# A change to a kernel

A Trainium2 kernel in Tile. Each change is traced through the code before it is run; then its result is given, and at the end why.

## The inputs

From the reference program:

~~~python
D_MODEL = 1024
BATCH = 1
SEQ = 512
DEPTH = 2
GRID_W = 64
CTX_LEN = 256
HEAD_DIM = 64
NA_HEADS = 8
NA_WIDTH = NA_HEADS * HEAD_DIM
WIN_R = 8
WIN_C = 16
GQA_Q_HEADS = 8
GQA_KV_HEADS = 2
GQA_GROUP = GQA_Q_HEADS // GQA_KV_HEADS
GQA_WIDTH = GQA_Q_HEADS * HEAD_DIM
GQA_KV_WIDTH = GQA_KV_HEADS * HEAD_DIM
Q_BLOCK = 128
ROPE_THETA = 10000.0
ROT_AXIS = HEAD_DIM // 2
EPS = 1e-6
SPLIT_SIZES = (NA_WIDTH, NA_WIDTH, GQA_KV_WIDTH, GQA_KV_WIDTH,
               NA_WIDTH, GQA_WIDTH, NA_WIDTH, GQA_WIDTH, D_MODEL, D_MODEL)
KV_COLS = 2 * NA_WIDTH + 2 * GQA_KV_WIDTH
IN_COLS = sum(SPLIT_SIZES)
kernel_name = "hybrid_na_gqa_prefix_dit"
_drawn_inputs = setup_inputs
def setup_inputs(seed: int = 0) -> dict:
    key = jax.random.key(seed)
    ks = jax.random.split(key, 16)
    f32 = jnp.float32
    nrm = lambda k, shape, s: jax.random.normal(k, shape, f32) * s
    return {
        "x": nrm(ks[0], (BATCH, SEQ, D_MODEL), 1.0),
        "c": nrm(ks[1], (BATCH, D_MODEL), 1.0),
        "ctx": nrm(ks[2], (BATCH, CTX_LEN, D_MODEL), 1.0),
        "c_ctx": nrm(ks[3], (D_MODEL,), 1.0),
        "w_ada": nrm(ks[4], (DEPTH, D_MODEL, 3 * D_MODEL), D_MODEL ** -0.5),
        "b_ada": nrm(ks[5], (DEPTH, 3 * D_MODEL), 0.02),
        "norm_g": 1.0 + nrm(ks[6], (DEPTH, D_MODEL), 0.05),
        "w_in": nrm(ks[7], (DEPTH, D_MODEL, IN_COLS), D_MODEL ** -0.5),
        "q_norm_a": 1.0 + nrm(ks[8], (DEPTH, HEAD_DIM), 0.05),
        "k_norm_a": 1.0 + nrm(ks[9], (DEPTH, HEAD_DIM), 0.05),
        "q_norm_b": 1.0 + nrm(ks[10], (DEPTH, HEAD_DIM), 0.05),
        "k_norm_b": 1.0 + nrm(ks[11], (DEPTH, HEAD_DIM), 0.05),
        "rpb": nrm(ks[12], (DEPTH, NA_HEADS, 2 * WIN_R - 1, 2 * WIN_C - 1), 0.1),
        "w_o_a": nrm(ks[13], (DEPTH, NA_WIDTH, D_MODEL), NA_WIDTH ** -0.5),
        "w_o_b": nrm(ks[14], (DEPTH, GQA_WIDTH, D_MODEL), GQA_WIDTH ** -0.5),
        "w_out": nrm(ks[15], (DEPTH, D_MODEL, D_MODEL), D_MODEL ** -0.5),
    }
def setup_inputs(seed=0):
    import zlib
    import numpy as np
    out = dict(_drawn_inputs(seed))
    spreads = {}
    factors = {'b_ada': 3.645,
     'norm_g': 3.98,
     'q_norm_a': 8.0,
     'k_norm_a': 8.0,
     'q_norm_b': 8.0,
     'k_norm_b': 8.0,
     'rpb': 8.0}
    for name, (base, spread) in spreads.items():
        noise = np.random.default_rng([zlib.crc32(name.encode()), seed]).standard_normal(out[name].shape)
        drawn = base * np.exp(spread * noise) if base else spread * noise
        out[name] = __import__('jax').numpy.asarray(drawn.astype(out[name].dtype))
    for name, factor in factors.items():
        out[name] = (out[name] * factor).astype(out[name].dtype)
    return out
~~~

## The kernel

This version passes the check below. Parts that the changes do not touch are left out, as marked.

~~~python
from contextlib import ExitStack
import concourse.bass as bass
import concourse.tile as tile
from concourse import mybir
from concourse._compat import with_exitstack
F32 = mybir.dt.float32
F32R = mybir.dt.float32r
BF16 = mybir.dt.bfloat16
F16 = mybir.dt.float16
AF = mybir.ActivationFunctionType
ALU = mybir.AluOpType
AX = mybir.AxisListType.X
DM = 1024
# ... lines 14 to 16 left out
HD = 64
GRID_W = 64
ROWS = 8
KT = DM // 128
# ... lines 21 to 36 left out
ON_ACT, ON_POOL, ON_SP = mybir.EngineType.Activation, mybir.EngineType.Pool, mybir.EngineType.SP
# ... lines 38 to 44 left out
C_AK, C_AV, C_BKV, C_AQ, C_BQ, C_AZ, C_BZ, C_GA, C_GB = (
# ... lines 46 to 50 left out
class Parts:
    def __init__(self, pool, own):
        self.pool, self.own = pool, own
    def tile(self, shape, dtype, tag, name, bufs):
        if tag in self.own:
            return self.own[tag]
        return self.pool.tile(shape, dtype, tag=tag, name=name, bufs=bufs)
@with_exitstack
def hybrid_kernel(es: ExitStack, tc, x, ctx, cvec, w_ada, w_ada0, small, gvec, w_in, w_o_a, w_o_b, w_out,
                  bias_int, bias_edge, rope, ident_d, out):
    nc = tc.nc
    V, S, G, T = nc.vector, nc.scalar, nc.gpsimd, nc.tensor
    cp = es.enter_context(tc.tile_pool(name="cp", bufs=1))
    bigp = es.enter_context(tc.tile_pool(name="bigp", bufs=9))
    wp = es.enter_context(tc.tile_pool(name="wp", bufs=8))
    sp = es.enter_context(tc.tile_pool(name="sp", bufs=3))
    ztp = es.enter_context(tc.tile_pool(name="ztp", bufs=2))
    drp = es.enter_context(tc.tile_pool(name="drp", bufs=1, space=bass.MemoryType.DRAM))
    uid = [0]
    def nm(s):
        uid[0] += 1
        return f"{s}_{uid[0]}"
    def big(name):
        return bigp.tile([128, 3072], F32, tag="big", name=nm(name))
    pm = {}
    def ps_pool(stack, kind, bufs, cols):
        pool = tc.tile_pool(name=nm("ps" + kind), bufs=bufs, space=bass.MemoryType.PSUM, reuse_waits="tile")
# ... lines 78 to 88 left out
        for kind, (bufs, cols) in kinds.items():
# ... lines 90 to 116 left out
    hx0 = [[big("hx") for _ in range(2)] for _ in range(2)]
    yT = [big("yT") for _ in range(2)]
    xts0, xe0 = [], []
    npool = es_n.enter_context(tc.tile_pool(name="nrm", bufs=2, reuse_waits="tile"))
    def load_x(t):
        xe = npool.tile([128, DM + 1], F32, tag="x", name=nm("x"), bufs=XB)
        G.memset(xe[:, DM:DM + 1], (DM * EPS) ** 0.5)
# ... lines 124 to 132 left out
    def ada_load(k):
        w = (npool.tile([128, 2048], F32, tag="rawx", name=nm("rawx"), bufs=RX) if k % 2 == 0
             else big("rawy")[:, 0:2048])
        nc.sync.dma_start(w, w_ada0[k])
        ada_w[k] = w
    def raw_tile():
        return wp.tile([128, 512], F32, tag="raw", name=nm("raw"), bufs=3)
    def load_raw(k):
        raw0.append(raw_tile())
        nc.sync.dma_start(raw0[k], w_in[0][128 * k:128 * k + 128, C_AK:C_AK + 512])
# ... lines 143 to 147 left out
            load_x(2 * k + 3)
    ada_load(3)
    ehalf = cp.tile([128, 32], F32, name="ehalf")
    G.memset(ehalf[:, 0:24], -0.5)
    cth = stp.tile([16, 128], F32, name="cth")
    csl = stp.tile([16, 128], F32, name="csl")
    asum = cp.tile([128, 24, 2, 2], F32, name="asum")
    scol = stp.tile([128, 8, 32], F32, name="scol")
    gcol = cp.tile([128, 68], F32, name="gcol")
    bsc = cp.tile([128, 2, 8], F32, name="bsc")
    g32 = cp.tile([128, 2, 8], F32, name="g32")
    zero = stp.tile([128, 256], F32, name="zero")
    V.memset(zero, 0.0)
    S.activation(cth, zero[0:16, 0:128], AF.Tanh)
    V.memset(scol, 0.0)
    def wake(n, cols):
        pt = psw(512, "t")
        for i in range(n):
            T.matmul(pt[:, :cols], zero[:, 0:128], zero[:, :cols], start=True, stop=True)
    def tanh():
        S.activation(cth, crow, AF.Tanh, scale=0.5)
    def silu():
        V.scalar_tensor_tensor(csl, cth, 1.0, crow, ALU.add, ALU.mult)
        V.tensor_scalar(csl, csl, 0.5, None, ALU.mult)
    def silu_b():
        pt = psw(16, "t")
        T.transpose(pt, csl, ident[0:16, 0:16])
        V.tensor_copy(scol[:, :, 0:2], pt.rearrange("p (v k) -> p k v", v=2))
    def constants():
        pt = psw(68, "t")
        T.transpose(pt, stg, ident[0:68, 0:68])
        V.tensor_copy(gcol, pt)
        V.tensor_scalar(bsc, gcol[:, 0:32].rearrange("p (l a k) -> p l a k", l=2, a=2)[:, :, 1, :], 1.0, None, ALU.add)
        V.tensor_scalar(g32, gcol[:, 32:48].rearrange("p (l k) -> p l k", l=2), 32.0, None, ALU.mult)
    modc = cp.tile([128, 2, 2, 16], F32, name="modc")
# ... lines 183 to 199 stand in the diff
        m = modc[:, 1].rearrange("p a b -> p (a b)")
        t = pool.tile([128, 32], F32, tag="mabs", name=nm("mabs"), bufs=1)
        s_h = pool.tile([128, 4], F32, tag="s_h", name=nm("s_h"), bufs=1)
        S.activation(t, m, AF.Abs, accum_out=s_h[:, 2:3])
        shrink(s_h[:, 2:3], s_h, s_h[0:1, 3:4], 1.0)
        V.tensor_scalar(m, m, s_h[:, 0:1], None, ALU.mult)
        V.tensor_tensor(dq[:, 0:1], s_h[:, 1:2], s_w[:, 1:2], ALU.mult)
        V.tensor_tensor(dq[:, 2:3], s_h[:, 0:1], s_w[:, 0:1], ALU.mult)
        V.tensor_scalar(dq[:, 1:2], dq[:, 0:1], 0.5, None, ALU.mult)
    def mod_finish(l, sums, k0, k1):
        n = k1 - k0
        sh, sc = modc[:, l, :, k0:k1], modc[:, l, :, 8 + k0:8 + k1]
        row = lambda a: a.unsqueeze(1).to_broadcast([128, 2, n])
        V.tensor_tensor(sh, sums[:, 0].rearrange("p k v -> p v k"), row(gcol[:, 16 * l + k0:16 * l + k1]), ALU.add)
        if n == 1:
            V.scalar_tensor_tensor(sc, sums[:, 1].rearrange("p k v -> p v k"), bsc[:, l, k0:k1],
                                   row(g32[:, l, k0:k1]), ALU.add, ALU.mult)
        else:
            V.tensor_tensor(sc, sums[:, 1].rearrange("p k v -> p v k"), row(bsc[:, l, k0:k1]), ALU.add)
            V.tensor_tensor(sc, sc, row(g32[:, l, k0:k1]), ALU.mult)
    ada_row = []
    def ada_part(q):
        k0, k1 = PARTS[q]
        m = k1 - k0
        pt = psw(256 * m, "t")
        ws = [(ada_w[k].rearrange("p (i n) -> p i n", n=256 * m), i) for k in range(k0, k1) for i in range(8 // m)]
        for i, (w, c) in enumerate(ws):
            j = i % 4
            T.matmul(pt[32 * j:32 * j + 32], scol[:, i, :], w[:, c, :], start=i < 4, stop=i > 3)
        def rest():
            row = npool.tile([128, 512], F32, tag="row", name=nm("row"), bufs=1)
            S.copy(row[:, :256 * m], pt)
            ada_row.append(row)
        return rest
    def ada_turn(q):
# ... lines 235 to 240 left out
        def rest():
            sums = npool.tile([128, 2, 2, 2], F32, tag="sums", name=nm("sums"))
            V.tensor_reduce(sums.rearrange("p a f v -> p (a f) v") if m == 2 else sums[:, :, 0],
                            pt.rearrange("p (f j v) -> p f v j", f=2 * m, j=4)[:, :, 0:2, :], AX, ALU.add)
            mod_finish(0, sums[:, :, 0:m], k0, k1)
        return rest
    def ada_steps(l, tiles, halves, nv, pool, queue=None):
        cb = {}
        def load(h):
            cb[h] = pool.tile([128, 2, 512], F32, tag="cb", name=nm("cb"), bufs=1)
            for v in range(nv):
                src = cd[8 * v + 4 * h:8 * v + 4 * h + 4].rearrange("k p -> (k p)").unsqueeze(0)
                nc.sync.dma_start(cb[h][:, v, :], src.to_broadcast([128, 512]))
# ... lines 254 to 256 left out
        def dot(h, i, v):
# ... lines 258 to 261 left out
            behind(ON_DVE, lambda: V.tensor_tensor_reduce(o, w, cb[h][:, v, :], 1.0, 0.0, ALU.mult, ALU.add,
                                                          asum[:, i, h, v:v + 1]))
        res = []
        for h in halves:
            res += [lambda h=h: load(h)] + [lambda h=h, i=i, v=v: dot(h, i, v) for i in tiles for v in range(nv)]
# ... lines 267 to 284 left out
    def make_hx(l, t, xt, hx, pool):
        full = pool.tile([128, 8, 128], F32, tag="full", name=nm("full"), bufs=1)
        ss = sp.tile([128, 1], F32, tag="ss1", name=nm("ss1"))
        S.activation(full.rearrange("p a b -> p (a b)"), xt, AF.Square, accum_out=ss)
        G.tensor_scalar(ss, ss, DM * EPS, None, ALU.add)
        G.tensor_tensor(ss, ss, ehalf[:, 0:1], ALU.pow)
        y = pool.tile([128, DM], F32, tag="y", name=nm("y"), bufs=2)
        V.tensor_scalar(y, xt, ss, None, ALU.mult)
        hp["late"] += [lambda h=h: turn_hx(l, t, y, h, hx, pool) for h in range(2)]
# ... lines 294 to 301 left out
            S.activation(full[:, k, :], pt[:, 128 * k:128 * k + 128], AF.Identity,
                         bias=modc[:, l, v, kk:kk + 1], scale=modc[:, l, v, 8 + kk:9 + kk])
        hi, lo = [a[:, 4 * h:4 * h + 4, 128 * t:128 * t + 128] for a in hx]
        V.tensor_copy(hi, full)
        V.tensor_tensor(lo, full, hi, ALU.subtract)
    def start_ss(t):
        junk = npool.tile([128, DM + 1], F32, tag="junk", name=nm("junk"), bufs=1)
        ss = npool.tile([128, 1], F32, tag="ss0", name=nm("ss0"), bufs=XB)
        S.activation(junk, xe0[t], AF.Square, accum_out=ss)
        def scale(h):
            V.tensor_scalar(xts0[t][:, 512 * h:512 * h + 512], xts0[t][:, 512 * h:512 * h + 512], ss, None, ALU.mult)
        def rest():
            G.tensor_tensor(ss, ss, ehalf[:, 0:1], ALU.pow)
            scale(0)
            return lambda: scale(1)
        return rest
    def start_turn(t, h):
        pt = psw(512, "t")
        for k in range(4):
            T.transpose(pt[:, 128 * k:128 * k + 128], xts0[t][:, 512 * h + 128 * k:512 * h + 128 * k + 128], ident)
        return lambda copy: copy(yT[h].rearrange("p (k n) -> p k n", k=4)[:, :, 128 * t:128 * t + 128],
                                 pt.rearrange("p (k n) -> p k n", k=4))
    def start_mod(k, n0, n1, eng=None):
        d = yT[k // 4].rearrange("p (k n) -> p k n", k=4)[:, k % 4, :]
        hi, lo = hx_k(hx0, 0, k), hx_k(hx0, 1, k)
        for v, (c0, c1) in enumerate(((n0, min(n1, 512)), (max(n0, 512), n1))):
            if c0 < c1:
                V.tensor_scalar(d[:, c0:c1], d[:, c0:c1], modc[:, 0, v, 8 + k:9 + k], modc[:, 0, v, k:k + 1],
                                ALU.mult, ALU.add)
        S.copy(R(hi[:, n0:n1]), d[:, n0:n1])
        return lambda e: e.tensor_tensor(R(lo[:, n0:n1]), d[:, n0:n1], hi[:, n0:n1], ALU.subtract)
    def split_hi(raw):
        hi = wp.tile([128, 512], F32R, tag="whi", name=nm("whi"), bufs=8)
        S.copy(hi, raw)
        return hi
    def split_lo(raw, hi, eng):
# ... lines 338 to 347 stand in the diff
        else:
            G.tensor_scalar(raw, raw, s_w[:, 0:1], None, ALU.mult)
            G.tensor_tensor(lo, raw, hi, ALU.subtract)
        return hi, lo
    def load_w(src, col0, n, nk, lo_eng, k0=0, own=None, bufs=8, scaled=False):
# ... lines 353 to 359 stand in the diff
                continue
            hi = pool.tile([128, 512], F32R, tag="whi" + x, name=nm("whi"), bufs=bufs)
            S.copy(hi[:, :n], raw[:, :n])
            lo = pool.tile([128, 512], F32R, tag="wlo" + x, name=nm("wlo"), bufs=bufs)
            e = lo_eng(k)
            e.tensor_tensor(lo[:, :n], raw[:, :n], F(hi[:, :n]), ALU.subtract)
            res.append((hi, lo))
        return res
# ... lines 368 to 374 stand in the diff
                hi, lo = split_scaled(raw, wp, "", 8, lo_eng(i))
                res += [(hi[:, c:c + 256], lo[:, c:c + 256]) for c in (0, 256)]
                continue
            hi = wp.tile([128, 512], F32R, tag="whi", name=nm("whi"), bufs=8)
            S.copy(hi, raw)
            lo = wp.tile([128, 512], F32R, tag="wlo", name=nm("wlo"), bufs=8)
            lo_eng(i).tensor_tensor(lo, raw, F(hi), ALU.subtract)
# ... lines 382 to 387 stand in the diff
        return hx[part][k // 4].rearrange("p (k n) -> p k n", k=4)[:, k % 4, :]
    def mm3(ps, lhs, rhs, first, last):
        T.matmul(ps, lhs[0], rhs[0], start=first, stop=False)
        T.matmul(ps, lhs[0], rhs[1], start=False, stop=False)
        T.matmul(ps, lhs[1], rhs[0], start=False, stop=last)
    def tok_mm(ps, w, n, a, t, k0, k1):
        for k in range(k0, k1):
            hi, lo = a(0, k), a(1, k)
            mm3(ps, (hi[:, 128 * t:128 * t + 128], lo[:, 128 * t:128 * t + 128]),
                (w[k][0][:, :n], w[k][1][:, :n]), k == 0, k == KT - 1)
    def tok_proj(w, n, a, t, evac):
        ps = psw(n)
        tok_mm(ps, w, n, a, t, 0, KT)
        evac(t, ps)
        turn_late(hp["lag"])
    def chan_proj(w, f, a, n0, n1, evac, late=0):
        ps = psw(n1 - n0)
        nk = len(w)
        wh = lambda k, i: w[k][i][:, 128 * f:128 * f + 128]
        act = lambda k, i: a(i, k)[:, n0:n1]
        for k in range(late):
            T.matmul(ps, wh(k, 0), act(k, 0), start=k == 0, stop=False)
            T.matmul(ps, wh(k, 1), act(k, 0), start=False, stop=False)
        for k in range(late):
            T.matmul(ps, wh(k, 0), act(k, 1), start=False, stop=False)
        for k in range(late, nk):
            mm3(ps, (wh(k, 0), wh(k, 1)), (act(k, 0), act(k, 1)), k == 0, k == nk - 1)
        evac(f, n0, n1, ps)
    hp = {"late": [], "lag": 0}
    def latest(engine, n):
        return [i.name for i in nc.cur_bb.bb.instructions if i.engine == engine][-n:]
    def behind(engine, fn, after=None):
        n = len(nc.cur_bb.bb.instructions)
        after = latest(engine, 1) if after is None else after
        fn()
        for i in nc.cur_bb.bb.instructions[n:]:
            if i.engine == engine:
                for last in after:
                    tc.add_manual_dep(i, last, mybir.DependencyInfo(
                        mybir.DependencyClass.NoSync, mybir.DependencyReason.DATA), reason="program order")
                after = [i.name]
    def turn_late(n):
        while len(hp["late"]) > n:
            behind(ON_PE, hp["late"].pop(0))
    def run(fill, n):
        for _ in range(min(n, len(fill))):
            fill.pop(0)()
    def open_heads(stack, name, bufs):
        hp["p"] = stack.enter_context(tc.tile_pool(name=name, bufs=bufs, reuse_waits="tile"))
        hp["sq"] = [hp["p"].tile([128, 8, HD + 1], F32, name=nm("sq"), bufs=1) for _ in range(2)]
        for sq in hp["sq"]:
            V.memset(sq[:, :, HD:HD + 1], HD * EPS)
    def set_eps():
        for sq in hp["sq"]:
            V.tensor_scalar(sq[:, :, HD:HD + 1], dq[:, 2:3].unsqueeze(1).to_broadcast([128, 8, 1]), dq[:, 2:3],
                            HD * EPS, ALU.mult, ALU.mult)
    def head_ss(ps, nh, ss):
        sq = hp["sq"][0]
        hp["sq"].reverse()
        S.activation(sq[:, :nh, 0:HD], ps.rearrange("p (h d) -> p h d", d=HD), AF.Square)
        V.tensor_reduce(ss, sq[:, :nh], AX, ALU.add)
    def head_pow(ss, n):
        G.tensor_tensor(ss, ss, ehalf[:, :n], ALU.pow)
# ... lines 451 to 459 left out
    def to_channels(*a):
        hp["late"].append(lambda: turn(*a))
# ... lines 462 to 481 left out
    def evac_na(dst, perm, g, bufs=2, copy=None):
        def f(t, ps):
            y = hp["p"].tile([128, 512], F32, tag="y", name=nm("y"), bufs=bufs)
# ... lines 485 to 491 left out
    def size(v, junk, mx):
        S.activation(junk, v, AF.Abs)
# ... lines 494 to 505 left out
    def rope_heads(npair, ps, rs, ta, tb, dst, t):
        nh, n = 2 * npair, 128 * npair
        y = hp["p"].tile([128, 512], F32, tag="ry", name=nm("ry"), bufs=2)
        mul_heads(y[:, :n], ps, rs, nh)
        r = hp["p"].tile([128, n], F32, tag=f"rr{npair}", name=nm("rr"), bufs=4 if npair == 1 else 3)
# ... lines 511 to 513 left out
        if tb is not None:
            G.tensor_tensor(yv, yv, tb.unsqueeze(1).to_broadcast([128, nh, 64]), ALU.mult)
# ... lines 516 to 519 left out
    def layer(l, hx, nxt, start):
        first = l == 0
# ... lines 522 to 525 left out
        W = w_in[l]
# ... lines 527 to 537 left out
        def fill_chunks(col0, dst, spill, silu, eng):
            def evac(f, n0, n1, ps):
# ... lines 540 to 546 left out
                if spill is not None:
                    (nc.sync if not first else G if silu else S).dma_start(spill[:, f, n0:n1], d)
            res = []
            for i in range(2):
                st = {}
                def ld(i=i, st=st):
                    st["w"] = load_w2(W, col0 + 256 * i, KT, eng, not first)
# ... lines 554 to 557 left out
        def tied(fn):
            behind(ON_DVE, fn, latest(ON_DVE, 4))
# ... lines 560 to 569 left out
        def g_chunks(c):
            col0 = (C_GA, C_GB, C_GA + 512, C_GB + 512)[c]
            return fill_chunks(col0, None, gs[c], False, mix_lo)
        gated = {}
        def hilo_tiles(name):
            return [big(name + part).rearrange("p (f n) -> p f n", f=4) for part in "hl"]
        def hilo(src, dst, fs, lo_eng=G, parts=((0, ntok),)):
# ... lines 577 to 583 left out
        def o_chunks(br, prepare, evac):
# ... lines 585 to 587 left out
            for i in range(4):
                st = {}
                def ld(i=i, st=st):
                    st["w"] = load_w2(src, 256 * i, 4, pool_lo if br == "b" and i == 0 else mix_lo)
# ... lines 592 to 596 left out
            return res
        def prepare():
            gated["a"] = hilo_tiles("ga")
            hilo(za, gated["a"], range(4))
            for c in (0, 2):
                tg[c] = big("tg")
                load_tg(c)
        def tg_part(c, f, n0, n1):
            return tg[2 * (f // 4) + c].rearrange("p (f n) -> p f n", f=4)[:, f % 4, n0:n1]
        def evac_a(f, n0, n1, ps):
            a = tg_part(0, f, n0, n1)
            V.scalar_tensor_tensor(a, a, 1.0, ps, ALU.add, ALU.mult)
        bgp_es = ExitStack()
        kav = big("ka").rearrange("p (j n) -> p j n", j=4)
        if first:
            w, pss = start()
            scale_gk()
            es_n.close()
            st_es.close()
            open_heads(bgp_es, f"cp{l}", 1)
            ys = []
            def evac_ak(ts):
                n = 8 * len(ts)
                ss = sp.tile([128, 32], F32, tag="ss32", name=nm("ss32"), bufs=1)
                for i, t in enumerate(ts):
                    y = hp["p"].tile([128, 512], F32, tag="y", name=nm("y"), bufs=YB)
                    (V.tensor_copy if t % 2 else S.copy)(y, pss[t])
                    head_ss(y, 8, ss[:, 8 * i:8 * i + 8])
                    ys.append(y)
                head_pow(ss[:, :n], n)
                for i, t in enumerate(ts):
                    mul_heads(ys[t], ys[t], ss[:, 8 * i:8 * i + 8], 8)
                    to_channels(ys[t], 4, kav, t, False, gk)
            evac_ak(AKG[0])
            hp["lag"] = 4
# ... lines 632 to 638 stand in the diff
                tok_proj(w, 512, a_hx, t, evac_na(kav, False, gk, 4))
            bg = gate_steps((0, 1), hp["p"])
            run(bg, 1)
        per_bg = -(-len(bg) // (3 + qt))
        vf = big("vf").rearrange("p (t n) -> p t n", t=6)
        vab = big("va")
        va = vab.bitcast(F16).rearrange("p (t h q d) -> p t h q d", t=6, h=8, q=2)
        vsa = sp.tile([128, 4], F32, tag="vsa", name=nm("vsa"), bufs=1)
        vmx = sp.tile([128, 8], F32, tag="vmx", name=nm("vmx"), bufs=1)
        def evac_va(t, ps):
            S.copy(vf[:, t, :], ps)
            size(ps, vab[:, 512 * t:512 * t + 512], vmx[:, t:t + 1])
        def split_va():
            V.tensor_reduce(vmx[:, 6:7], vmx[:, 0:6], AX, ALU.max)
            shrink(vmx[:, 6:7], vsa, vsa[0:1, 2:3], 0.5 / P_UP)
            if not first:
                V.tensor_scalar(vsa[:, 1:2], vsa[:, 1:2], dq[:, 0:1], dq[:, 0:1], ALU.mult, ALU.mult)
# ... lines 656 to 662 stand in the diff
                if t == 0:
                    for ts in AKG[1:]:
                        evac_ak(ts)
                hp["lag"] = max(2, hp["lag"] - (t > 0))
# ... lines 667 to 673 stand in the diff
        for c in range(4):
            gates += g_chunks(c)
        fill = in_order(fill + gates[:n_na])
        run(fill, 2)
        for t in range(qt):
            tok_proj(w, 512, a_hx, t, evac_na(qav, True, gq, YB if first else 4))
            if t == 0:
                split_va()
            run(bg, per_bg)
        run(bg, len(bg))
        for i in range(PRE_NA * len(spans)):
            run(fill, 1)
            turn_late(1 if i == 0 else 0)
        turn_late(0)
        bgp_es.close()
        if True:
            def softmax_tail(p, n, r, total, pieces, on_act=False):
                V.reciprocal(r, r)
                V.tensor_scalar(r, r, P_UP, None, ALU.mult)
                for i, (c0, c1) in enumerate(pieces):
                    if on_act:
                        S.activation(p[:, c0:c1], p[:, c0:c1], AF.Copy, scale=r[:, i:i + 1])
                    else:
                        V.tensor_scalar(p[:, c0:c1], p[:, c0:c1], r[:, i:i + 1], 0.0, ALU.mult, ALU.add,
                                        accum_out=total[:, 1:2])
            def transpose_split(blocks, n0=0, n1=512):
                att["turn"] += 1
                pt = psw(512, "s" if att["spare"] and att["turn"] % 2 else "t")
                for src, c0 in blocks:
                    if c0 is None:
                        T.transpose(pt.rearrange("p (s n) -> p s n", n=64)[:, 0:8:7, :], src, ident)
                    else:
                        T.transpose(pt[:, c0:c0 + 128], src, ident)
                if att["spare"]:
                    hl = p_tile().bitcast(F16)
                else:
                    hl = att["p"].tile([128, 1024], F16, tag="pt", name=nm("pt"), bufs=att["nt"])
# ... lines 711 to 714 left out
            def head_out(po, e, dst, eng=None, back=None):
# ... lines 716 to 725 left out
                (eng or G).tensor_tensor(dst, dst, a, ALU.mult)
            def turned(p, n, out, eng):
                if att["w"] == 512 and n == 512:
                    h = att["p"].tile([128, 2, n], F16, tag="hc", name=nm("hc"), bufs=1)
                else:
                    h = att["p"].tile([128, 2, n], F16, tag="h", name=nm("h"), bufs=att["nh"])
# ... lines 732 to 754 left out
            def stage_k(src, e, kh, kl, dup):
# ... lines 756 to 758 left out
                (G if dup else V).tensor_tensor(rows(kl, e), k, F(rows(kh, e)), ALU.subtract)
# ... lines 760 to 774 left out
            def ctx_scores(q, kh, kl, ct, late=True):
# ... lines 776 to 785 left out
                for i in range(2):
                    S.activation(p[:, 256 * i:256 * i + 256], pss[:, 256 * i:256 * i + 256], AF.Exp,
                                 bias=mx[:, i:i + 1], accum_out=r[:, i:i + 1])
                if not late:
                    softmax_tail(p, 512, r, mx, [(0, 256), (256, 512)])
                turned(p, 512, ct.rearrange("p a i k n -> p (a i k) n"), G)
# ... lines 792 to 826 left out
            turns = big("ht").bitcast(F16)
            def na_scores(h, q, kh, kl):
# ... lines 829 to 831 left out
                for i in range(4):
# ... lines 833 to 836 left out
                    else:
                        o = 128 * (i - 1)
                        step = 512 - o
                        def sl(k, o=o, step=step):
                            a = k[:, o:o + 256]
                            return bass.AP(tensor=a.tensor, offset=a.offset,
                                           ap=[a.ap[0], [step, 2], [1, 256]])
# ... lines 844 to 850 left out
                    S.activation(p[:, :512], p[:, :512], AF.Exp, bias=mx[:, 0:1], scale=-1.0,
                                 accum_out=r[:, 0:1])
                    softmax_tail(p, 512, r[:, 0:1], mx, [(0, 512)], i in NA_ACT)
                    at = [(0, 64, 0), (448, 512, 64)] if i == 0 else [(128 * i - 64, 128 * i + 64, 0)]
                    turned(p[:, 256:512], 256, [(ht[:, :, a:b], n, n + b - a) for a, b, n in at], G)
                    ps_.append(p)
                    run(att["bg"], 1)
                return ps_, ht
            def na_values(h, ps_):
# ... lines 860 to 878 left out
                head_out(po, e, zv[64 * e:64 * e + 64, h // 2, 0:512], V if h == 7 else G, vsa[:, 1:2])
                return vsl
            def pipeline(fill, spread, scores_of, values_of, last=None, bg=[]):
                n = len(fill)
                prev = None
                for h in range(8):
# ... lines 885 to 888 left out
                    run(fill, len(fill) - (n - n * min(h + 1, spread) // spread))
                    prev = st
                if last is not None:
                    run(fill, len(fill))
                    last()
                run(bg, len(bg))
                att["spare"] = True
                values_of(7, prev)
                run(fill, len(fill))
# ... lines 898 to 919 left out
            tails = latest(ON_ACT, 6)
            na_es.close()
            open_ps(x=5)
            bp_es = ExitStack()
            open_heads(bp_es, f"bp{l}", 2)
            tabs = hp["p"].tile([128, 2, 2, 4, 64], F32, name=nm("tabs"), bufs=1)
            cosn = hp["p"].tile([128, 512], F32, tag="cosn", name=nm("cosn"), bufs=1)
            cosn = cosn.rearrange("p (a t n) -> p a t n", a=2, t=4)
            nc.sync.dma_start(cosn, rope)
            gbc = hp["p"].tile([128, 2, 64], F32, name=nm("gbc"), bufs=1)
            nc.sync.dma_start(gbc, gvec[:, 128 * l:128 * l + 128].to_broadcast([128, 128]))
            V.tensor_scalar(gbc[:, 1, :], gbc[:, 1, :], 8.0, None, ALU.mult)
            def make_tabs(i):
                for j in range(2):
                    V.tensor_tensor(tabs[:, i, j], cosn[:, j],
                                    gbc[:, i, :].unsqueeze(1).to_broadcast([128, 4, 64]), ALU.mult)
            make_tabs(1)
            vf = hp["p"].tile([128, 6, 128], F32, name=nm("vf"), bufs=1)
            vbig = big("vb")
            vb = vbig[:, 0:768].bitcast(F16).rearrange("p (t h q d) -> p t h q d", t=6, h=2, q=2)
            vs = vbig[:, 2944:2946]
            kbv = hp["p"].tile([128, 1, 768], F32, name=nm("kb"), bufs=1)
            gk = R(big("gk")).rearrange("p (a n) -> p a n", a=4)
            gkt = [(gk[:, 2 * e], gk[:, 2 * e + 1]) for e in range(2)]
            def evac_bkv(t, ps):
                rs = head_rstd(ps[:, 0:128], 2)
                if t < 4:
                    rope_heads(1, ps[:, 0:128], rs, tabs[:, 1, 0, t], tabs[:, 1, 1, t], kbv, t)
                else:
                    rope_heads(1, ps[:, 0:128], rs, gbc[:, 1, :], None, kbv, t)
                S.copy(vf[:, t, :], ps[:, 128:256])
            def split_vb():
                size(vf.rearrange("p t n -> p (t n)"), vbig[:, 1152:1920], vbig[:, 2946:2947])
                shrink(vbig[:, 2946:2947], vs, vbig[0:1, 2948:2949], 0.5)
                if not first:
                    V.tensor_scalar(vs[:, 1:2], vs[:, 1:2], dq[:, 0:1], dq[:, 0:1], ALU.mult, ALU.mult)
# ... lines 956 to 969 stand in the diff
                behind(ON_ACT, load_q, tails)
            hp["lag"] = 3
            for t in range(6):
                tok_proj(w, 256, a_hx, t, evac_bkv)
                if t == 2:
                    behind(ON_DVE, lambda: make_tabs(0))
                run(bg, 1)
                run(wb, 2)
            hp["lag"] = 2
            qbv = big("qb").rearrange("p (j n) -> p j n", j=4)
            fill = in_order(gates[n_na:] + o_chunks("a", prepare, evac_a), first)
            run(fill, 2)
            def evac_bq(t, ps):
                rs = head_rstd(ps, 8)
                if t < 4:
                    rope_heads(4, ps, rs, tabs[:, 0, 0, t], tabs[:, 0, 1, t], qbv, t)
                else:
                    rope_heads(4, ps, rs, gbc[:, 0, :], None, qbv, t)
# ... lines 988 to 994 stand in the diff
                    e = STAGE_T.index(t)
                    stage_k(kbv[:, 0, :], e, gkt[e][0], gkt[e][1], True)
            zb = big("zb")
            for i in range(PRE_GQ * len(spans)):
                run(fill, 1)
                turn_late(1 if i == 0 else 0)
            bp_es.close()
            gq_es = open_att(f"gq{l}", 768, NP_GQ[l], 0, NH_GQ[l])
            open_ps(s=(2, 1024), v=(1, 512))
            if first:
                pm["v_for"] = (2,)
            nc.sync.dma_start(zb.rearrange("p (f n) -> p f n", f=4)[:, :, :ntok], zs[:, :, :ntok])
            V.memset(vbig[:, 2950:2951], -P_LOG)
            lift = vbig[:, 2950:2951].to_broadcast([128, 768])
            def gq_scores(q, kh, kl):
                ht = att["p"].tile([128, 4, 12, 128], F16, tag="ht", name=nm("ht"), bufs=2)
                r = att["p"].tile([128, 4], F32, tag="r4", name=nm("r4"), bufs=3)
                for i in range(4):
                    pss = ps_score(768)
                    scores(pss, q[:, 128 * i:128 * i + 128], kh, kl,
                           [(0, 512, cut(0, 512)), (512, 256, cut(512, 768))])
                    p = p_tile()
                    mx = sp.tile([128, 2], F32, tag="mx", name=nm("mx"), bufs=8)
                    V.tensor_tensor_reduce(p, pss, lift, -1.0, 3e38, ALU.add, ALU.min, mx[:, 0:1])
                    S.activation(p, pss, AF.Exp, bias=mx[:, 0:1], accum_out=r[:, i:i + 1])
                    turned(p, 768, ht[:, i], G if i in SPLIT_POOL else V)
                    run(att["bg"], 1)
                return ht, r
            def gq_values(h, st):
                ht, r = st
                e, kv = h % 2, h // 4
                def vsl(t):
                    return vb[:, t, kv].rearrange("p q d -> p (q d)")
                dst = zb.rearrange("p (f n) -> p f n", f=4)[64 * e:64 * e + 64, h // 2, 0:512]
                divide(psw(512, "t"), r, e, dst, vs[:, 1:2])
# ... lines 1030 to 1034 left out
                head_out(po, e, dst, V if h == 7 else G)
                return vsl
            def gq_first(h):
                kh, kl = gkt[h // 4]
                q = stage_q(qbv[:, h // 2, :], h % 2)
                ht = gq_scores(q, kh, kl)
                if not first:
                    return ht, None
                if h % 2 == 0:
                    ct = vbig[:, 2432:2944].bitcast(F16).rearrange("p (a i k n) -> p a i k n", a=2, i=2, k=2)
                else:
                    ct = att["p"].tile([128, 2, 2, 2, 128], F16, tag="ct", name=nm("ct"), bufs=1)
                return ht, ctx_scores(q, kh, kl, ct)
            def early():
                for c in (1, 3):
                    tg[c] = big("tg")
                    load_tg(c)
                gated["b"] = hilo_tiles("gb")
                hilo(zb, gated["b"], range(3))
            own = {"cb": vbig[:, 1152:2176].rearrange("p (v n) -> p v n", v=2),
                   "junk": vbig[:, 2176:2432].bitcast(BF16)}
            bg = gate_steps((1,), Parts(att["p"], own)) if first else []
            pipeline(fill, 8, gq_first, values_of(zb, gq_values, vs[:, 1:2], True), early, bg)
            gq_es.close()
        with tc.tile_pool(name=f"mrg{l}", bufs=1, reuse_waits="tile") as mp:
            open_ps(x=5)
            extra = lambda name: mp.tile([128, 3072], F32, tag="extra", name=nm(name))
            gv = mp.tile([128, nv, DM], F32, tag="gate", name=nm("gate"), bufs=1)
            for v in range(nv):
                src = gd[l][8 * v:8 * v + 8].rearrange("k p -> (k p)").unsqueeze(0)
                nc.sync.dma_start(gv[:, v, :], src.to_broadcast([128, DM]))
            hilo(zb, gated["b"], [3], V, spans)
            mg = []
            def evac_b(f, n0, n1, ps):
                a, b = tg_part(0, f, n0, n1), tg_part(1, f, n0, n1)
                V.scalar_tensor_tensor(b, b, 1.0, ps, ALU.add, ALU.mult)
                V.tensor_tensor(a, a, b, ALU.add)
                hi, lo = [m[:, f % 4, n0:n1] for m in mg[f // 4]]
                S.copy(R(hi), a)
# ... lines 1074 to 1080 stand in the diff
                if i % 2 == 0:
# ... lines 1082 to 1089 stand in the diff
                xt = xv[t // 3][:, t % 3, :]
                nc.sync.dma_start(xt, x_src(t) if first else xs1[128 * t:128 * t + 128, :])
                xts.append(xt)
            a_m = lambda part, k: R(mg[k // 4][part][:, k % 4, :])
            bg = ada_steps(1, range(16), (1,), 2, mp, G) + [lambda: ada_mod(1), lambda: scale_mod(mp)] if first else []
            run(bg, 1)
            per_bg = -(-len(bg) // nt)
            for n in range(2):
                w = load_w(w_out[l], 512 * n, 512, KT, mix_lo)
                def evac_o(t, ps, n=n):
                    cs = slice(512 * n, 512 * n + 512)
                    t1 = mp.tile([128, 512], F32, tag="t1", name=nm("t1"), bufs=2)
                    V.tensor_tensor(t1, ps, gv[:, 0 if t < 4 else 1, cs], ALU.mult)
                    xt = xts[t]
                    V.tensor_tensor(xt[:, cs], xt[:, cs], t1, ALU.add)
                    if not first:
                        nc.sync.dma_start(o_lat[16 * t:16 * t + 16][:, :, cs], xt[:, cs])
                    elif n == 1:
                        if t < 4:
                            G.dma_start(xs1[128 * t:128 * t + 128, :], xt)
                        late.append(lambda: make_hx(1, t, xt, nxt(), mp))
                late = []
                if first and n == 1:
                    hp["lag"] = 2
                for t in range(nt):
# ... lines 1115 to 1120 stand in the diff
            if not first:
                for c0, c1 in ((0, 256), (256, 512)):
                    ws = [(hi[:, c0:c1], lo[:, c0:c1]) for hi, lo in w]
                    cs = slice(512 + c0, 512 + c1)
                    ps = psw(c1 - c0)
                    tok_mm(ps, ws, c1 - c0, a_m, nt - 1, 0, KT)
                    t1 = mp.tile([128, 512], F32, tag="t1", name=nm("t1"), bufs=2)[:, :c1 - c0]
                    V.tensor_tensor(t1, ps, gv[:, 0, cs], ALU.mult)
                    xt = xts[nt - 1]
                    V.tensor_tensor(xt[:, cs], xt[:, cs], t1, ALU.add)
                    (nc.sync if c0 else S).dma_start(o_lat[16 * nt - 16:16 * nt][:, :, cs], xt[:, cs])
    def in_turn(fn):
        for e in (ON_PE, ON_DVE, ON_ACT, ON_POOL, ON_SP):
            fn = lambda e=e, fn=fn: behind(e, fn)
        fn()
    def start():
        w, pss, later = [], [], list(range(3, 6))
        def prod(k, t, part=None):
            if len(pss) <= t:
                pss.append(psw())
            hi, lo = [R(hx_k(hx0, i, k)[:, 128 * t:128 * t + 128]) for i in range(2)]
            if part != 1:
                T.matmul(pss[t], hi, w[k][0], start=k == 0, stop=False)
                T.matmul(pss[t], hi, w[k][1], start=False, stop=False)
            if part != 0:
                T.matmul(pss[t], lo, w[k][0], start=False, stop=k == KT - 1)
        def body():
            half1, los = [], []
            def split_w(k, hi):
                w.append(split_lo(raw0[k], hi, V))
                if k + 3 < KT:
                    load_raw(k + 3)
            wake(6, 256)
            norm0 = start_ss(0)
            tanh()
            half1.append(norm0())
# ... lines 1157 to 1251 left out
            for k in range(2, KT):
# ... lines 1253 to 1255 left out
                for t in range(6):
# ... lines 1257 to 1262 left out
                    if k + 1 < KT:
# ... lines 1264 to 1285 left out
    def nxt():
        if not hx1:
            hx1.extend([big("hx").bitcast(F16).rearrange("p (k n) -> p k n", k=8) for _ in range(2)])
# ... lines 1289 to 1291 left out
_INS = ['x', 'ctx', 'cvec', 'w_ada', 'w_ada0', 'small', 'gvec', 'w_in', 'w_o_a', 'w_o_b', 'w_out',
# ... lines 1293 to 1355 left out
~~~

## The check

Each version is built for the chip and then run in the instruction-level simulator with its race detector on. The run must end, and the outputs must be finite and agree with the reference within bounds. A version can fail by a data race, a semaphore race, a deadlock, NaN or inf, wrong values, a read of memory that it has not written, or a refusal by the build. The simulator fills memory that was never written with NaN and refuses most reads of bytes that still belong to an earlier tile. Tile gives a tile its slot at its first write; tiles of one tag take their slots in the order in which the code first writes them, while other ready work may be reordered; a deadlock over slots is found when the kernel is built. The race detector takes semaphore waits and drains, with what follows from them, as order. Queue order serves between TensorE's matmuls and transposes, except in the row-tile case below; on another engine it does not order a compute instruction's write after an earlier compute instruction's read, whatever the distance. It also counts as data races, when nothing orders them, two engines on one PSUM bank and 32-partition quadrant, reads included; two matmuls from different row tiles of one tiling mode into one bank and quadrant; and two Pool instructions in which different Q7 cores both read or both write the same 16 partitions, the cores being counted from each operand's start partition. A wait on an engine's compute instruction covers its earlier compute instructions. Most reads of SBUF or PSUM bytes last written under another tensor's name are refused, padding included.

## Change 1, to the kernel above

~~~diff
--- before.py
+++ after.py
@@ -183,17 +183,26 @@
     s_w, dq = ehalf[:, 24:28], ehalf[:, 28:31]
     def bound_steps(a, b, pool, space):
         n = b - a
-        sums = pool.tile([128, n + 1], F32, tag="wsum", name=nm("wsum"), bufs=1)
+        sums = pool.tile([128, n + 1], F32, name=nm("wsum"), bufs=1)
+        def piece(i):
+            return space[:, 768 * (i % 4):768 * (i % 4) + 672]
+        def load(i):
+            k, c = i // 8, 672 * (i % 8)
+            G.dma_start(piece(i), w_in[1][128 * k:128 * k + 128, c:c + 672])
         def step(i):
-            k, c = i // 8, 672 * (i % 8)
-            t = space[:, 768 * (i % 4):768 * (i % 4) + 672]
-            S.dma_start(t, w_in[1][128 * k:128 * k + 128, c:c + 672])
-            S.activation(t, t, AF.Abs, accum_out=sums[:, i - a:i - a + 1])
+            if i == a:
+                for j in range(a, min(a + 4, b)):
+                    load(j)
+                return
+            m = i - 1
+            behind(ON_ACT, lambda: S.activation(piece(m), piece(m), AF.Abs, accum_out=sums[:, m - a:m - a + 1]))
+            if m + 4 < b:
+                load(m + 4)
         def done():
             if a:
                 V.tensor_copy(sums[:, n:n + 1], s_w[:, 2:3])
             V.tensor_reduce(s_w[:, 2:3], sums[:, 0:n + (a > 0)], AX, ALU.max)
-        return [lambda i=i: step(i) for i in range(a, b)] + [done]
+        return [lambda i=i: step(i) for i in range(a, b + 1)] + [done]
     def bound_done():
         shrink(s_w[:, 2:3], s_w, s_w[0:1, 3:4], 1.0)
     def scale_mod(pool):
@@ -338,10 +347,12 @@
         lo = wp.tile([128, 512], F32R, tag="wlo", name=nm("wlo"), bufs=8)
         eng.tensor_tensor(lo, raw, F(hi), ALU.subtract)
         return hi, lo
+    def raw_l1():
+        return wp.tile([128, 512], F32, tag="wlo", name=nm("raw"), bufs=8)
     def split_scaled(raw, pool, x, bufs, eng):
         n = raw.shape[-1]
-        hi = pool.tile([128, 512], F32, tag="whi" + x, name=nm("whi"), bufs=bufs).bitcast(F16)[:, :n]
-        lo = pool.tile([128, 512], F32, tag="wlo" + x, name=nm("wlo"), bufs=bufs).bitcast(F16)[:, :n]
+        pair = pool.tile([128, 512], F32, tag="whi" + x, name=nm("whi"), bufs=bufs).bitcast(F16)
+        hi, lo = pair[:, 0:n], pair[:, 512:512 + n]
         S.activation(hi, raw, AF.Copy, scale=s_w[:, 0:1])
         if eng is V:
             V.scalar_tensor_tensor(lo, raw, s_w[:, 0:1], hi, ALU.mult, ALU.subtract)
@@ -353,7 +364,7 @@
         pool, x = (wp, "") if own is None else (own, "x")
         res = []
         for k in range(k0, k0 + nk):
-            raw = raw_tile()
+            raw = raw_l1() if scaled else raw_tile()
             nc.sync.dma_start(raw[:, :n], src[128 * k:128 * k + 128, col0:col0 + n])
             if scaled:
                 res.append(split_scaled(raw[:, :n], pool, x, bufs, lo_eng(k)))
@@ -368,7 +379,7 @@
     def load_w2(src, col0, nk, lo_eng, scaled=False):
         res = []
         for i in range(nk // 2):
-            raw = raw_tile()
+            raw = raw_l1() if scaled else raw_tile()
             nc.sync.dma_start(raw.rearrange("p (k n) -> p k n", k=2),
                               src[256 * i:256 * i + 256, col0:col0 + 256].rearrange("(k p) n -> p k n", k=2))
             if scaled:
@@ -382,6 +393,7 @@
             res += [(hi[:, c:c + 256], lo[:, c:c + 256]) for c in (0, 256)]
         return res
     pool_lo = lambda k: G
+    vec_lo = lambda k: V
     bq_lo = lambda k: G if k % 4 == 0 else V
     mix_lo = lambda k: V if k % 2 == 1 else G
     def hx_k(hx, part, k):
@@ -632,7 +644,7 @@
             bg = ada_steps(1, range(16), (0,), 2, hp["p"])
         else:
             open_heads(bgp_es, f"cp{l}", 1)
-            w = load_w(W, C_AK, 512, KT, mix_lo, scaled=True)
+            w = load_w(W, C_AK, 512, KT, vec_lo, scaled=True)
             set_eps()
             hp["lag"] = 2
             for t in range(6):
@@ -656,7 +668,7 @@
             for t in range(0, 6, 2):
                 halves(vf[:, t:t + 2, :].rearrange("p t (h d) -> p (t h) d", d=64),
                        va[:, t:t + 2].rearrange("p t h q d -> p (t h) q d"), vsa[:, 0:1])
-        w = load_w(W, C_AV, 512, KT, mix_lo, scaled=not first)
+        w = load_w(W, C_AV, 512, KT, mix_lo if first else vec_lo, scaled=not first)
         for t in range(6):
             tok_proj(w, 512, a_hx, t, evac_va)
             if first:
@@ -667,7 +679,7 @@
             if t > 2:
                 run(bg, per_bg)
         qav = big("qa").rearrange("p (j n) -> p j n", j=4)
-        w = load_w(W, C_AQ, 512, KT, mix_lo, own=hp["p"], scaled=not first)
+        w = load_w(W, C_AQ, 512, KT, mix_lo if first else vec_lo, own=hp["p"], scaled=not first)
         za = big("za")
         fill = fill_chunks(C_AZ, lambda: za, None, True, mix_lo) + fill_chunks(C_BZ, None, zs, True, mix_lo)
         gates = []
@@ -956,14 +968,15 @@
                 halves(vf.rearrange("p t (h d) -> p (t h) d", h=2), vb.rearrange("p t h q d -> p (t h) q d"),
                        vs[:, 0:1])
             bg = gate_steps((0,), hp["p"]) if first else []
-            wb = bound_steps(0, 36, hp["p"], big("wb")) if first else []
-            w = load_w2(W, C_BKV, KT, mix_lo, not first)
+            wb = bound_steps(0, 28, hp["p"], big("wb")) if first else []
+            w = load_w2(W, C_BKV, KT, mix_lo if first else vec_lo, not first)
             if not first:
                 set_eps()
             w_q = []
             def load_q():
-                w_q.extend(load_w(W, C_BQ, 512, 4, bq_lo, scaled=not first)
-                           + load_w(W, C_BQ, 512, 4, bq_lo, 4, hp["p"], 4, not first))
+                lo = bq_lo if first else vec_lo
+                w_q.extend(load_w(W, C_BQ, 512, 4, lo, scaled=not first)
+                           + load_w(W, C_BQ, 512, 4, lo, 4, hp["p"], 4, not first))
             if first:
                 load_q()
             else:
@@ -988,7 +1001,7 @@
             for t in range(qt):
                 tok_proj(w_q, 512, a_hx, t, evac_bq)
                 run(bg, 2)
-                run(wb, 4 if t < 5 else len(wb))
+                run(wb, 3 if t < 5 else len(wb))
                 if t == STAGE_T[0]:
                     split_vb()
                 if t in STAGE_T:
@@ -1074,7 +1087,7 @@
                 V.tensor_tensor(R(lo), a, hi, ALU.subtract)
             chunks = o_chunks("b", None, evac_b)
             chunks[0][0]()
-            wb = bound_steps(36, 64, mp, extra("wb")) + [bound_done] if first else []
+            wb = bound_steps(28, 46, mp, extra("wb")) if first else []
             for i in range(4):
                 if i < 3:
                     chunks[i + 1][0]()
@@ -1082,8 +1095,11 @@
                     mg.append(hilo_tiles("m"))
                 for piece in chunks[i][1]:
                     piece()
-                    run(wb, 2)
+                    run(wb, 1)
             nt = 6 if first else 4
+            if first:
+                run(wb, len(wb))
+                wb = bound_steps(46, 64, mp, big("wb")) + [bound_done]
             xv = [a.rearrange("p (t n) -> p t n", t=3) for a in (big("xt0"), extra("xt1"))]
             xts = []
             for t in range(nt):
@@ -1115,6 +1131,8 @@
                     if not first and n == 1 and t == nt - 1:
                         break
                     tok_proj(w, 512, a_m, t, evac_o)
+                    if first:
+                        run(wb, 5)
                     run(bg, per_bg)
                     run(late, len(late))
                 turn_late(0)
~~~

### Trace

1. The hunks in order.
   - `bound_steps`: drops `tag="wsum"`, adds `piece` and `load`, moves the DMA from `S` to `G`, puts the Abs behind `ON_ACT`, and returns one more step.
   - `raw_l1`: a [128,512] F32 tile in `wp`, tag `wlo`, bufs 8. `split_scaled` puts hi and lo in one `whi` tile.
   - `load_w`, `load_w2`: scaled raws come from `raw_l1`.
   - `vec_lo`: used in layer 1 for AK, AV, AQ, BKV and BQ.
   - Bound ranges become 0-28, 28-46 and 46-64. Runs become 3 per token in bp, 1 per merge piece plus a flush, and 5 per merge `tok_proj`. The third range uses a `big` tile.

2. Piece geometry. `space[:, 768*(i%4) : +672]` ends at 2304+672=2976, inside 3072. Source: i=0 gives k=0,c=0; i=27 gives k=3,c=2016; i=63 gives k=7,c=4704, ending at 5376. IN_COLS is 4·512+2·128+2·512+2·1024=5376, and rows end at 1024. Both ends are in bounds.

3. Is each piece loaded once before its Abs? Range 0-28: step 0 loads 0..3. Step 1 has m=0, runs Abs on piece 0 and loads 4 into slot 0. Step 14 has m=13 and loads 17 into slot 1. Step 24 has m=23 and loads 27; step 25 has m=24, and 28<28 is false. Step 28 has m=27. Range 46-64: the first four slots are 2,3,0,1, all distinct; the last load is 63 at m=59, and the last Abs is m=63. Every Abs follows its own load.

4. Can `load(m+4)` overwrite a piece still being read? It is traced after Abs m on the same columns. Tile tracks WAR and WAW across Pool's DMA and ACT and generates the wait. The Trainium skill ("DMA: Bandwidth & Descriptors") says the full completion count is what shows that data has landed; Tile waits on the DMA for the next Abs. An fp32 to fp32 plain copy is legal from Pool.

5. Could the NoSync edge from `behind` replace a real data wait? Abs m gets an edge to the latest ACT instruction. With `run(wb, 3)` that is often Abs m-1, which touches another piece and another column of `sums`. Piece reuse is four apart and goes through a DMA. Whatever the previous ACT instruction is, the operands of Abs m are the piece, filled by DMA, and its own accumulator column. No true dependency is shared with the edge, and it points backward in program order, so it makes no cycle.

6. `sums`. For 0-28, columns 0..27 are written and `sums[:, 0:28]` is read. For 28-46, n=18: columns 0..17 come from Abs, column 18 is copied from `s_w[:, 2:3]`, and 0:19 is read. 46-64 has the same shape. `s_w[:, 2:3]` is first written by the a=0 `done`. All read bytes are written.

7. Does the untagged tile with bufs=1 deadlock in `mp`? Whether the two calls share a default tag or not, the first one's `done` is traced by `run(wb, len(wb))` before the second list even starts. With a shared tag the second first-write waits only for earlier instructions. Size is 76 bytes each against 116 before, so growth is at most about two padding units; no sum is called for.

8. Step counts. bp: 29+1=30 entries. Six BKV tokens run 12, five query tokens 15, and the sixth runs the last 3, before `bp_es.close()`. Merge, first list: 19+1=20; pieces take some, and the flush takes all the rest before `xt1` is written. `extra("xt1")` shares the one `extra` slot, but its first write is later in code than the first list's last access. The slot frees.

9. Third list: 19+`done`+`bound_done`=21 entries, at 5 per token: finished at t=4 of n=0. Does `scale_mod` read `s_w` too early? It is the last of `bg`. At t=4 `run(wb, 5)` stands before `run(bg, per_bg)`. With the visible steps (one load, 32 dots, the two closing ones) 34 remain after `run(bg,1)` and `per_bg` is 6, so five tokens run 30 and `scale_mod` falls at t=5. Exact length depends on left-out lines of `ada_steps`, but with the ceiling division an end before t=4 would need a short list, and 34 or more entries exclude it. `shrink` has then set `s_w[:, 0:1]` and `[:, 1:2]`.

10. `big` slots, nine of them. At the third list's first write the live tiles in code order are four `m` tiles and `xt0`; `tg` and `gated["b"]` had their last reads in the chunks. `wb` makes 6 and `hx1` adds 2, giving 8. The tile() call for `wb` stands before `xt0`'s, but the slot comes at the first write, in `run(wb, 5)`, after `xt0`'s DMA. No wait on a later reader appears.

11. The packed pair. F32 [128,512] bitcast to F16 is 1024 columns; `hi` is 0:n and `lo` 512:512+n, n=512 in AK, AV, AQ, BQ and in `load_w2`'s raw. All 2048 bytes per partition are used, with no overlap. Does anything still read `lo` as its own tile? `load_w2` slices `lo[:, c:c+256]` and `tok_mm` slices `[:, :n]`, both relative to the view. The matmul operands remain F16.

12. V path: `scalar_tensor_tensor(lo, raw, s_w[:, 0:1], hi, ...)` writes the upper half while reading the lower, all at partition 0, so the quadrant hang that the Trainium skill ("VectorE: DVE Perf Modes") describes cannot form. G path, still used through `mix_lo`: `tensor_scalar(raw, raw, ...)` overwrites raw after ACT read it; that is cross-engine WAR on one tile, which Tile waits on. Pool then reads F32 raw and F16 hi in SBUF, with no PSUM operand.

13. Could `raw_l1` in tag `wlo` deadlock? A scaled load formerly held one `wlo` slot until its matmuls; now it holds one only from the DMA to the lo subtraction. Raw k and split k are adjacent in code, so the code-order peak of `wlo` does not exceed the old one. `whi` still has one tile per load. At the layer boundary the eight `wlo` of the second w_out half are read by matmuls traced before the AK load. For AV, eight `whi` pairs wait on AK matmuls traced earlier. In `own=hp["p"]`, `wlox` vanishes in layer 1, so space shrinks.

14. Stale bytes: the raw DMA fills all 512 F32 columns of a slot last held as F32R `wlo`, under its own name, before ACT or V reads. The F16 halves fill the pair before matmuls. Nothing unwritten is read.

15. Values: the maximum still covers all 64 pieces, and V's scaled subtraction was already the odd-k path. Forecast: a pass. The riskiest new access is the Pool DMA refilling `piece(m)` after the in-place Abs; `load(m + 4)` traced after `behind(ON_ACT, ...)` on the same columns closes it with Tile's wait. Remaining doubt rests on left-out slot use and pool totals.

Verdict before the run: it passes the check (chance of passing: 84 in 100).

### Result

The version passed the check. It also gave the right result on a Trainium2 chip.

## Why change 1 passed

A near version deadlocked:

~~~text
DeadlockException: Deadlock detected!
Tile xt1_1241_6387 (needed by I-6391, InstDMACopy from kernel.py::1104) is waiting for a slot of tag 'extra' of pool 'mrg0' (bufs=1); all of that tag's slots are held by wb_1200_6038.
Tile rawb_1303_6682 (needed by I-6683, InstDMACopy from kernel.py::265) is waiting for a slot of tag 'rawb' of pool 'mrg0' (bufs=4); all of that tag's slots are held by rawb_1293_6626, rawb_1295_6631, rawb_1297_6636, rawb_1301_6677.
Tile t1_1308_6722 (needed by I-6723, InstTensorTensor from kernel.py::1115) is waiting for a slot of tag 't1' of pool 'mrg0' (bufs=2); all of that tag's slots are held by t1_1292_6623, t1_1300_6674.
[cut]
~~~

From that version to this one:

~~~diff
--- before.py
+++ after.py
@@ -184,5 +184,5 @@
     def bound_steps(a, b, pool, space):
         n = b - a
-        sums = pool.tile([128, n + 1], F32, tag="wsum", name=nm("wsum"), bufs=1)
+        sums = pool.tile([128, n + 1], F32, name=nm("wsum"), bufs=1)
         def piece(i):
             return space[:, 768 * (i % 4):768 * (i % 4) + 672]
@@ -1088,5 +1088,5 @@
             chunks = o_chunks("b", None, evac_b)
             chunks[0][0]()
-            wb = bound_steps(28, 64, mp, extra("wb")) + [bound_done] if first else []
+            wb = bound_steps(28, 46, mp, extra("wb")) if first else []
             for i in range(4):
                 if i < 3:
@@ -1098,4 +1098,7 @@
                     run(wb, 1)
             nt = 6 if first else 4
+            if first:
+                run(wb, len(wb))
+                wb = bound_steps(46, 64, mp, big("wb")) + [bound_done]
             xv = [a.rearrange("p (t n) -> p t n", t=3) for a in (big("xt0"), extra("xt1"))]
             xts = []
@@ -1129,7 +1132,7 @@
                         break
                     tok_proj(w, 512, a_m, t, evac_o)
+                    if first:
+                        run(wb, 5)
                     run(bg, per_bg)
-                    if first:
-                        run(wb, 4)
                     run(late, len(late))
                 turn_late(0)
~~~

The place that could most easily have broken is the single `extra` slot of the merge pool. `bound_steps(28, 46, mp, extra("wb"))` and `extra("xt1")` share that tag, with one buffer. The code flushes the first list with `run(wb, len(wb))` before any `xt` DMA. Every access to the `extra` piece tile is therefore traced before `xt1` is first written. Pieces 46 to 63 go to `big("wb")`, which has another pool and tag.

In the near version one list, `bound_steps(28, 64, mp, extra("wb"))`, still ran at `run(wb, 4)` inside the token loop. Its message says that `xt1` waits for `extra`, held by `wb`. With `xt1` unloaded, the adds `xt[:, cs] + t1` of tokens 3 to 5 cannot run, which fits the two held `t1` slots. The link from there back to the late `Abs` steps is likely queue-order edges made by `behind` together with the held `rawb` slots. Part of it lies in left-out lines.

The rule is that a slot is freed only after all of its tile's accesses; it comes from Tile's release behaviour and from the message. The other risk, refilling a piece, is closed by tracing `load(m + 4)` after the `Abs` of the same columns.

The trace in hindsight. The forecast was right. Step 8 decided it: 19+1=20 entries, all flushed before `xt1` is written. Recounted: 30 entries as 12+15+3; 21 entries at 5 per token, ending at t=4; 34 left in `bg`, 6 per token, so `scale_mod` falls at t=5; 76 bytes against 116.

Step 5's "points backward in program order, so it makes no cycle" covers edges alone, not edges combined with slot waits; step 8 supplies that part. Steps 9, 10 and 13 rest partly on left-out lines: the rest of `ada_steps`, the live `big` tiles and other slot users. The pass settles the doubts on slots and pool totals for the build. The chip run gave the right result.

To carry over. When background steps on a tile are spread over later work, check that its last access is traced before the next tile of a one-buffer tag is first written. If it is not, check whether the late steps can depend on that next tile through queue-order edges or other slots.
